# A change to a kernel

A Trainium2 kernel in Tile. Each change is traced through the code before it is run; then its result is given, and at the end why.

## The inputs

From the reference program:

~~~python
D_MODEL = 2048
BATCH = 1
SEQ = 256
DEPTH = 1
SB_HEADS = 8
SB_HEAD_DIM = 128
SB_WIDTH = SB_HEADS * SB_HEAD_DIM
SB_BLOCK = 128
SSD_D_INNER = 2048
SSD_HEAD_DIM = 64
SSD_HEADS = SSD_D_INNER // SSD_HEAD_DIM
SSD_GROUPS = 8
SSD_HEADS_PER_GROUP = SSD_HEADS // SSD_GROUPS
SSD_STATE = 128
SSD_CONV = 4
SSD_CHUNK = 256
SSD_CONV_CH = SSD_D_INNER + 2 * SSD_GROUPS * SSD_STATE
MEM_LEN = 256
MEM_HEADS = 4
MEM_HEAD_DIM = 256
MEM_WIDTH = MEM_HEADS * MEM_HEAD_DIM
N_BRANCHES = 3
NORM_EPS = 1e-6
IN_SPLITS = (SB_WIDTH, SB_WIDTH, SB_WIDTH, SB_WIDTH,
             SSD_D_INNER, SSD_CONV_CH, SSD_HEADS,
             MEM_WIDTH, MEM_WIDTH,
             N_BRANCHES * D_MODEL)
IN_WIDTH = sum(IN_SPLITS)
kernel_name = 'hybrid_stickbreak_ssd_memory_gated'
_drawn_inputs = setup_inputs
def setup_inputs(seed: int = 0) -> dict:
    key = jax.random.key(seed)
    ks = jax.random.split(key, 20)
    def dense(k, fan_in, fan_out):
        return jax.random.normal(k, (DEPTH, fan_in, fan_out), jnp.float32) * fan_in ** -0.5
    def gain(k, dim):
        return 1.0 + 0.02 * jax.random.normal(k, (DEPTH, dim), jnp.float32)
    dt0 = jnp.exp(jax.random.uniform(ks[8], (DEPTH, SSD_HEADS), jnp.float32,
                                     float(np.log(1e-3)), float(np.log(1e-1))))
    dt_bias = dt0 + jnp.log(-jnp.expm1(-dt0))
    a_log = jnp.log(jax.random.uniform(ks[9], (DEPTH, SSD_HEADS), jnp.float32, 1.0, 16.0))
    return {
        'x': jax.random.normal(ks[0], (BATCH, SEQ, D_MODEL), jnp.float32),
        'mem': jax.random.normal(ks[1], (BATCH, MEM_LEN, D_MODEL), jnp.float32),
        'norm_w': gain(ks[2], D_MODEL),
        'mem_norm_w': gain(ks[3], D_MODEL),
        'w_in': dense(ks[4], D_MODEL, IN_WIDTH),
        'b_gate': 0.01 * jax.random.normal(ks[5], (DEPTH, N_BRANCHES * D_MODEL), jnp.float32),
        'conv_w': jax.random.normal(ks[6], (DEPTH, SSD_CONV, SSD_CONV_CH), jnp.float32) * SSD_CONV ** -0.5,
        'conv_b': 0.01 * jax.random.normal(ks[7], (DEPTH, SSD_CONV_CH), jnp.float32),
        'dt_bias': dt_bias,
        'a_log': a_log,
        'd_skip': 1.0 + 0.1 * jax.random.normal(ks[10], (DEPTH, SSD_HEADS), jnp.float32),
        'ssd_norm_w': gain(ks[11], SSD_D_INNER),
        'w_mem_kv': dense(ks[12], D_MODEL, 2 * MEM_WIDTH),
        'w_branch_sb': dense(ks[13], SB_WIDTH, D_MODEL),
        'w_branch_ssd': dense(ks[14], SSD_D_INNER, D_MODEL),
        'w_branch_mem': dense(ks[15], MEM_WIDTH, D_MODEL),
        'w_out': dense(ks[16], D_MODEL, D_MODEL),
        'final_norm_w': 1.0 + 0.02 * jax.random.normal(ks[17], (D_MODEL,), jnp.float32),
    }
def setup_inputs(seed=0):
    import zlib
    import numpy as np
    out = dict(_drawn_inputs(seed))
    spreads = {}
    factors = {'norm_w': 3.555,
     'mem_norm_w': 8.0,
     'b_gate': 26.698,
     'conv_b': 58.076,
     'ssd_norm_w': 48.512,
     'final_norm_w': 8.01,
     'd_skip': 8.0}
    for name, (base, spread) in spreads.items():
        noise = np.random.default_rng([zlib.crc32(name.encode()), seed]).standard_normal(out[name].shape)
        drawn = base * np.exp(spread * noise) if base else spread * noise
        out[name] = __import__('jax').numpy.asarray(drawn.astype(out[name].dtype))
    for name, factor in factors.items():
        out[name] = (out[name] * factor).astype(out[name].dtype)
    return out
~~~

## The kernel

This version passes the check below.

~~~python
import math
from collections import deque
from contextlib import ExitStack
import concourse.bass as bass
import concourse.tile as tile
from concourse import mybir
from concourse.masks import make_identity
from concourse._compat import with_exitstack
F32 = mybir.dt.float32
F32R = mybir.dt.float32r
AF = mybir.ActivationFunctionType
ALU = mybir.AluOpType
AX = mybir.AxisListType
P = 128
D = 2048
T = 256
NKT = D // P
GW = 512
KC = 2
EPS = 1e-6
RAWB = 4
WARM = 8
NEG = -1.0e30
SB_HEADS = 8
MEM_HEADS = 4
SSD_GROUPS = 8
SSD_HEADS = 32
C_SBQ, C_SBK, C_SBV, C_SBZ = 0, 1024, 2048, 3072
C_SSDZ, C_XBC, C_DT = 4096, 6144, 10240
C_MEMQ, C_MEMZ, C_GATE = 10272, 11296, 12320
@with_exitstack
def trunk_kernel(
    ctx: ExitStack,
    tc: tile.TileContext,
    x, mem, norm_w, mem_norm_w, w_in, b_gate, conv_w, conv_b, dt_bias, a_log,
    d_skip, ssd_norm_w, w_mem_kv, w_branch_sb, w_branch_ssd, w_branch_mem,
    w_out, final_norm_w, out,
):
    nc = tc.nc
    const = ctx.enter_context(tc.tile_pool(name="const", bufs=1))
    big = ctx.enter_context(tc.tile_pool(name="big", bufs=16))
    stage = ctx.enter_context(tc.tile_pool(name="stage", bufs=3))
    tmp = ctx.enter_context(tc.tile_pool(name="tmp", bufs=2))
    sm = ctx.enter_context(tc.tile_pool(name="sm", bufs=4))
    dram = ctx.enter_context(tc.tile_pool(name="dram", bufs=1, space=bass.MemoryType.DRAM))
    psA = ctx.enter_context(tc.tile_pool(name="psA", bufs=4, space=bass.MemoryType.PSUM))
    psB = ctx.enter_context(tc.tile_pool(name="psB", bufs=4, space=bass.MemoryType.PSUM))
    cnt = [0]
    def nm(s):
        cnt[0] += 1
        return f"{s}_{cnt[0]}"
    def slot(shape, dt=F32, n="slot"):
        return big.tile(shape, dt, tag="slot", name=nm(n))
    def t4(shape, n="t4"):
        return tmp.tile(shape, F32, tag="t4", name=nm(n), bufs=3)
    def ta(shape, n):
        return tmp.tile(shape, F32, tag="ta", name=nm(n), bufs=3)
    def tb(shape, n, dt=F32):
        return tmp.tile(shape, dt, tag="tb", name=nm(n), bufs=4)
    def tq(shape, n):
        return tmp.tile(shape, F32, tag="tq", name=nm(n), bufs=2)
    def small(shape, n="small"):
        return sm.tile(shape, F32, tag="small", name=nm(n), bufs=12)
    def bank(shape, n="bank"):
        return psB.tile(shape, F32, tag="bank", name=nm(n))
    pinned = [True]
    def pin(ins):
        return tc.keep_in_program_order(ins) if pinned[0] else ins
    memw = const.tile([P, 16], F32, name="memw")
    vecs = const.tile([P, 64], F32, name="vecs")
    convw = const.tile([P, 4, 32], F32, name="convw")
    normw, ssdw, convb = vecs[:, 0:16], vecs[:, 16:32], vecs[:, 32:64]
    vrows_m = tb([16, P], "vrows_m")
    nc.scalar.dma_start(vrows_m, mem_norm_w.rearrange("(r c) -> r c", c=P))
    ones = const.tile([P, P], F32, name="ones")
    nc.gpsimd.memset(ones, 1.0)
    ident = const.tile([P, P], F32, name="ident")
    make_identity(nc, ident)
    mhalf = const.tile([P, 2], F32, name="mhalf")
    nc.gpsimd.memset(mhalf, -0.5)
    fold = const.tile([64, 32], F32, name="fold")
    nc.gpsimd.tensor_tensor(fold, ident[0:64, 0:32], ident[0:64, 32:64], ALU.add)
    warm = bank([P, P], "warm")
    for _ in range(WARM):
        nc.tensor.matmul(warm, ones, ones, start=True, stop=True)
    vp = bank([P, 16], "vp")
    pin(nc.tensor.transpose(vp, vrows_m, ident[0:16, 0:16]))
    pin(nc.vector.tensor_copy(memw, vp))
    upper = const.tile([P, P], F32, name="upper")
    nc.gpsimd.affine_select(out=upper, in_=ones, compare_op=ALU.is_gt, fill=0.0,
                            base=0, pattern=[[-1, P]], channel_multiplier=1)
    lower = const.tile([P, P], F32, name="lower")
    nc.gpsimd.affine_select(out=lower, in_=ones, compare_op=ALU.is_ge, fill=0.0,
                            base=0, pattern=[[1, P]], channel_multiplier=-1)
    smask = const.tile([P, 3, P], F32, name="smask")
    nc.gpsimd.memset(smask, 0.0)
    for i in (0, 2):
        nc.gpsimd.affine_select(out=smask[:, i], in_=smask[:, 1], compare_op=ALU.is_gt,
                                fill=NEG, base=0, pattern=[[1, P]], channel_multiplier=-1)
    dmask = const.tile([P, P], F32, name="dmask")
    nc.gpsimd.affine_select(out=dmask, in_=smask[:, 1], compare_op=ALU.is_ge,
                            fill=NEG, base=0, pattern=[[1, P]], channel_multiplier=-1)
    hrow = const.tile([P, 3, SSD_HEADS], F32, name="hrow")
    dtb, arow, drow = hrow[:, 0], hrow[:, 1], hrow[:, 2]
    rs_mem = const.tile([P, 2], F32, name="rs_mem")
    rs_x = const.tile([P, 2], F32, name="rs_x")
    rbc_m = const.tile([P, T], F32, name="rbc_m")
    rbc_x = const.tile([P, T], F32, name="rbc_x")
    dts = const.tile([P, 2, SSD_HEADS], F32, name="dts")
    nac = const.tile([P, 2, SSD_HEADS], F32, name="nac")
    edge = const.tile([P, 2, SSD_HEADS], F32, name="edge")
    def rsqrt_mean(dst, ss, n, k):
        m = small([P, k], "ms")
        nc.gpsimd.tensor_scalar(m, ss, 1.0 / n, EPS, ALU.mult, ALU.add)
        nc.gpsimd.tensor_tensor(dst, m, mhalf[:, 0:k], ALU.pow)
    def split(hi, lo, src, scale=None):
        h32 = hi.bitcast(F32)
        if scale is None:
            pin(nc.scalar.activation(hi, src, AF.Copy))
            pin(nc.vector.tensor_tensor(lo, src, h32, ALU.subtract))
        else:
            pin(nc.scalar.activation(hi, src, AF.Copy, scale=scale))
            pin(nc.vector.scalar_tensor_tensor(lo, src, scale, h32, ALU.mult, ALU.subtract))
    class Cols:
        def __init__(self, nk, n):
            self.hi = [slot([P, 8, T], F32R, n + "h") for _ in range(nk // 8)]
            self.lo = [slot([P, 8, T], F32R, n + "l") for _ in range(nk // 8)]
        def at(self, kt):
            return self.hi[kt // 8][:, kt % 8], self.lo[kt // 8][:, kt % 8]
    lanes = [deque(), deque()]
    post = deque()
    turn = [0]
    def advance(lane):
        while lane:
            try:
                next(lane[0])
                return
            except StopIteration:
                lane.popleft()
    def pump():
        turn[0] += 1
        if post:
            post.popleft()()
        advance(lanes[turn[0] % 2])
    def drain():
        while lanes[0] or lanes[1] or post:
            pump()
    def load_chunk(w, c0, width, k0, kc):
        raw = stage.tile([P, kc, width], F32, tag="raw", name=nm("raw"), bufs=RAWB)
        nc.sync.dma_start(
            raw, w[k0 * P:(k0 + kc) * P, c0:c0 + width].rearrange("(k p) n -> p k n", p=P))
        return raw
    def gemm(lhs, nk, w, c0, evac, cols=False, before=None, pumps=True,
             sizes=None):
        acc = [psA.tile([P, GW], F32, tag="acc", name=nm("acc")) for _ in range(2)]
        k0 = 0
        for kc in sizes or [KC] * (nk // KC):
            raw = load_chunk(w, c0, GW, k0, kc)
            if before is not None:
                before(k0)
            wh = stage.tile([P, kc, GW], F32R, tag="wh", name=nm("wh"))
            wl = stage.tile([P, kc, GW], F32R, tag="wl", name=nm("wl"))
            split(wh, wl, raw)
            for j in range(kc):
                kt = k0 + j
                lh, ll = lhs.at(kt)
                first, last = kt == 0, kt == nk - 1
                if cols:
                    for b in range(4):
                        a = acc[b // 2][:, (b % 2) * T:(b % 2 + 1) * T]
                        bs = slice(b * P, (b + 1) * P)
                        nc.tensor.matmul(a, wh[:, j, bs], lh, start=first and b % 2 == 0,
                                         stop=False, skip_group_check=True)
                        nc.tensor.matmul(a, wh[:, j, bs], ll, start=False, stop=False,
                                         skip_group_check=True)
                        nc.tensor.matmul(a, wl[:, j, bs], lh, start=False, stop=last,
                                         skip_group_check=True)
                    continue
                for t in range(2):
                    a = acc[t]
                    tt = slice(t * P, (t + 1) * P)
                    nc.tensor.matmul(a, lh[:, tt], wh[:, j], start=first, stop=False)
                    nc.tensor.matmul(a, lh[:, tt], wl[:, j], start=False, stop=False)
                    nc.tensor.matmul(a, ll[:, tt], wh[:, j], start=False, stop=last)
            k0 += kc
            if pumps:
                pump()
        if cols:
            acc = [a.rearrange("p (b t) -> p b t", t=T) for a in acc]
        evac(acc)
    def to_cols(dst, b0, scale):
        def evac(acc):
            for pr in range(2):
                nc.vector.tensor_tensor(dst[:, b0 + 2 * pr:b0 + 2 * pr + 2], acc[pr],
                                        scale.unsqueeze(1).to_broadcast([P, 2, T]), ALU.mult)
        return evac
    def spread(dst, rs):
        dg = tq([P, 2, P], "dg")
        ps = bank([P, T], "rbc")
        for t in range(2):
            nc.vector.tensor_scalar(dg[:, t], ident, rs[:, t:t + 1], None, ALU.mult)
            nc.tensor.matmul(ps[:, t * P:(t + 1) * P], ones, dg[:, t], start=True, stop=True)
        nc.vector.tensor_copy(dst, ps)
    def to_split_cols(dst, b0, scale):
        def evac(acc):
            for pr in range(2):
                u = tq([P, 2, T], "u")
                nc.vector.tensor_tensor(u, acc[pr], scale.unsqueeze(1).to_broadcast([P, 2, T]),
                                        ALU.mult)
                bs = slice(b0 + 2 * pr, b0 + 2 * pr + 2)
                split(dst.hi[0][:, bs], dst.lo[0][:, bs], u)
        return evac
    def to_split_rows(hi, lo, c0, scales):
        def evac(acc):
            for t in range(2):
                split(hi[:, t, c0:c0 + GW], lo[:, t, c0:c0 + GW], acc[t],
                      scale=scales[:, t:t + 1])
        return evac
    def to_rows(dst, c0, scales):
        def evac(acc):
            for t in range(2):
                nc.scalar.activation(dst[:, t, c0:c0 + GW], acc[t], AF.Copy,
                                     scale=scales[:, t:t + 1])
        return evac
    def load_rows(src, n):
        rows = [slot([P, D], F32, n) for _ in range(2)]
        def part(c0, c1):
            for t in range(2):
                nc.sync.dma_start(rows[t][:, c0:c1], src[t * P:(t + 1) * P, c0:c1])
        return rows, part
    def rows_to_cols(rows, dst, w, k0):
        ps = bank([P, 2, T], "xt")
        for j in range(2):
            for t in range(2):
                nc.tensor.transpose(ps[:, j, t * P:(t + 1) * P],
                                    rows[t][:, (k0 + j) * P:(k0 + j + 1) * P], ident)
        for j in range(2):
            hi, lo = dst.at(k0 + j)
            split(hi, lo, ps[:, j], scale=w[:, k0 + j:k0 + j + 1])
    def row_squares(rows, ss, q):
        for t in range(2):
            junk = tq([P, 512], "junk")
            pin(nc.scalar.activation(junk, rows[t][:, q * 512:(q + 1) * 512], AF.Square,
                                     accum_out=ss[:, t, q:q + 1]))
    def row_scales(dst, ss):
        s1 = small([P, 2], "s1")
        pin(nc.vector.tensor_reduce(s1, ss, AX.X, ALU.add))
        rsqrt_mean(dst, s1, D, 2)
    memT = Cols(NKT, "memT")
    hT = Cols(NKT, "hT")
    mrows, mload = load_rows(mem, "mrows")
    xrows, xload = load_rows(x, "xrows")
    ss_m = const.tile([P, 2, 4], F32, name="ss_m")
    ss_x = const.tile([P, 2, 4], F32, name="ss_x")
    kT = Cols(8, "kT")
    vh = slot([P, 2, 1024], F32R, "vh")
    vl = slot([P, 2, 1024], F32R, "vl")
    def before0(k0):
        if k0 % 2:
            return
        if k0 == 0:
            mload(2 * P, 4 * P)
            mload(4 * P, 8 * P)
        elif k0 in (2, 4):
            mload((k0 + 2) * 2 * P, (k0 + 4) * 2 * P)
        rows_to_cols(mrows, memT, memw, k0)
        if k0 >= 8:
            row_squares(mrows, ss_m, (k0 - 8) // 2)
        if k0 == 14:
            row_scales(rs_mem, ss_m)
    def x_steps():
        ps = bank([P, P], "cwp")
        vrows_a = tb([P, P], "vrows_a")
        vrows_b = tb([64, P], "vrows_b")
        nc.scalar.dma_start(vrows_b[0:16], norm_w.rearrange("(r c) -> r c", c=P))
        nc.scalar.dma_start(vrows_b[16:32], ssd_norm_w.rearrange("(r c) -> r c", c=P))
        nc.scalar.dma_start(vrows_b[32:64], conv_b.rearrange("(r c) -> r c", c=P))
        nc.scalar.dma_start(vrows_a, conv_w.rearrange("j (r c) -> (j r) c", c=P))
        for i, v in enumerate((dt_bias, a_log, d_skip)):
            nc.scalar.dma_start(hrow[:, i], v.partition_broadcast(P))
        yield
        nc.tensor.transpose(ps, vrows_a, ident)
        nc.vector.tensor_copy(convw.rearrange("p a b -> p (a b)"), ps)
        ps = bank([P, 64], "vecp")
        nc.tensor.transpose(ps, vrows_b, ident[0:64, 0:64])
        nc.vector.tensor_copy(vecs, ps)
        spread(rbc_m, rs_mem)
        yield
        for k0 in range(0, NKT, 2):
            rows_to_cols(xrows, hT, normw, k0)
            if k0 >= 8:
                row_squares(xrows, ss_x, (k0 - 8) // 2)
            yield
        row_scales(rs_x, ss_x)
        spread(rbc_x, rs_x)
    mload(0, 2 * P)
    gemm(memT, NKT, w_mem_kv, 1024, to_split_rows(vh, vl, 0, rs_mem), before=before0,
         pumps=False, sizes=[1, 1] + [2] * 7)
    pinned[0] = False
    for q in range(4):
        xload(q * 512, (q + 1) * 512)
    lanes[0].append(x_steps())
    gemm(memT, NKT, w_mem_kv, 1024 + GW, to_split_rows(vh, vl, GW, rs_mem))
    for g in range(2):
        gemm(memT, NKT, w_mem_kv, g * GW, to_split_cols(kT, 4 * g, rbc_m), cols=True)
    drain()
    wdt = tb([P, NKT, SSD_HEADS], "wdt")
    nc.sync.dma_start(wdt, w_in[:, C_DT:C_DT + SSD_HEADS].rearrange("(k p) n -> p k n", p=P))
    wd2 = tmp.tile([P, NKT, 2, SSD_HEADS], F32R, tag="t4", name=nm("wd2"), bufs=3)
    split(wd2[:, :, 0], wd2[:, :, 1], wdt)
    qM = Cols(8, "qM")
    zM = slot([P, 8, T], F32, "zM")
    zS = slot([P, 8, T], F32, "zS")
    for g in range(2):
        gemm(hT, NKT, w_in, C_MEMQ + g * GW, to_split_cols(qM, 4 * g, rbc_x), cols=True)
    for dst, c0 in ((zM, C_MEMZ), (zS, C_SBZ)):
        for g in range(2):
            gemm(hT, NKT, w_in, c0 + g * GW, to_cols(dst, 4 * g, rbc_x), cols=True)
    for z in (zM, zS):
        for q in range(2):
            ins = nc.scalar.activation(z[:, 4 * q:4 * q + 4], z[:, 4 * q:4 * q + 4], AF.Silu)
    with tc.issue_after(ins.ins):
        explog = nc.scalar.preload_act_table_set("natural_log_exp_and_others")
    oM = Cols(8, "oM")
    def mem_head(h):
        lg = bank([P, 2, T], "mlg")
        for t in range(2):
            for d in range(2):
                qh, ql = (a[:, t * P:(t + 1) * P] for a in qM.at(2 * h + d))
                kh, kl = kT.at(2 * h + d)
                nc.tensor.matmul(lg[:, t], qh, kh, start=(d == 0), stop=False)
                nc.tensor.matmul(lg[:, t], qh, kl, start=False, stop=False)
                nc.tensor.matmul(lg[:, t], ql, kh, start=False, stop=(d == 1))
        yield
        mx = small([P, 2], "mx")
        nc.vector.tensor_reduce(mx, lg, AX.X, ALU.max)
        nmx = small([P, 2], "nmx")
        nc.vector.tensor_scalar(nmx, mx, -1.0 / 16.0, None, ALU.mult)
        pr = ta([P, 2, T], "mpr")
        sums = small([P, 2], "sums")
        with tc.issue_after(explog.ins):
            for t in range(2):
                nc.scalar.activation(pr[:, t], lg[:, t], AF.Exp, bias=nmx[:, t:t + 1],
                                     scale=1.0 / 16.0, accum_out=sums[:, t:t + 1])
        rec = small([P, 2], "rec")
        nc.vector.reciprocal(rec, sums)
        for t in range(2):
            nc.vector.tensor_scalar(pr[:, t], pr[:, t], rec[:, t:t + 1], None, ALU.mult)
        yield
        pp = bank([P, 2, T], "mpp")
        for m in range(2):
            for t in range(2):
                nc.tensor.transpose(pp[:, m, t * P:(t + 1) * P], pr[:, t, m * P:(m + 1) * P],
                                    ident)
        ph = tb([P, 2, T], "mph", F32R)
        pl = tb([P, 2, T], "mpl", F32R)
        split(ph, pl, pp)
        yield
        po = bank([P, 2, T], "mpo")
        for d in range(2):
            for m in range(2):
                cs = slice(h * T + d * P, h * T + (d + 1) * P)
                nc.tensor.matmul(po[:, d], vh[:, m, cs], ph[:, m], start=(m == 0), stop=False)
                nc.tensor.matmul(po[:, d], vh[:, m, cs], pl[:, m], start=False, stop=False)
                nc.tensor.matmul(po[:, d], vl[:, m, cs], ph[:, m], start=False, stop=(m == 1))
        yield
        o = tq([P, 2, T], "mo")
        nc.vector.tensor_tensor(o, po, zM[:, 2 * h:2 * h + 2], ALU.mult)
        split(oM.hi[0][:, 2 * h:2 * h + 2], oM.lo[0][:, 2 * h:2 * h + 2], o)
        yield
    acT = dram.tile([SSD_HEADS, T], F32, name="acT")
    def dt_steps():
        acc = bank([64, T], "dtp")
        for kt in range(NKT):
            for i, part in enumerate(hT.at(kt)):
                nc.tensor.matmul(acc, wd2[:, kt].rearrange("p a b -> p (a b)"), part,
                                 start=(kt + i == 0), stop=(kt == NKT - 1 and i == 1))
            if kt % 4 == 3:
                yield
        dT = tq([64, T], "dT")
        nc.vector.tensor_tensor(dT, acc, rbc_x[0:64], ALU.mult)
        yield
        acc = bank([P, 2, SSD_HEADS], "dtr")
        for t in range(2):
            nc.tensor.matmul(acc[:, t], dT[:, t * P:(t + 1) * P], fold, start=True, stop=True)
        yield
        w = t4([P, 8, 2, SSD_HEADS], "dtw")
        xv, ab, den, r, z, po, adt = (w[:, i] for i in range(7))
        nc.vector.tensor_tensor(xv, acc, dtb.unsqueeze(1).to_broadcast([P, 2, SSD_HEADS]),
                                ALU.add)
        av = w[:, 7, 0]
        nc.scalar.activation(ab, xv, AF.Abs)
        with tc.issue_after(explog.ins):
            nc.scalar.activation(ab, ab, AF.Exp, scale=-1.0)
            nc.scalar.activation(av, arow, AF.Exp)
        yield
        nc.vector.tensor_scalar(den, ab, 2.0, None, ALU.add)
        nc.vector.reciprocal(r, den)
        nc.vector.tensor_tensor(r, r, ab, ALU.mult)
        nc.vector.tensor_tensor(z, r, r, ALU.mult)
        nc.vector.tensor_scalar(po, z, 2.0 / 19.0, 2.0 / 17.0, ALU.mult, ALU.add)
        for k in range(15, 0, -2):
            nc.vector.tensor_tensor(po, po, z, ALU.mult)
            nc.vector.tensor_scalar(po, po, 2.0 / k, None, ALU.add)
            if k % 4 == 3:
                yield
        nc.vector.tensor_tensor(po, po, r, ALU.mult)
        nc.vector.scalar_tensor_tensor(dts.rearrange("p a b -> p (a b)"),
                                       xv.rearrange("p a b -> p (a b)"), 0.0,
                                       po.rearrange("p a b -> p (a b)"), ALU.max, ALU.add)
        nc.vector.tensor_tensor(adt, dts, av.unsqueeze(1).to_broadcast([P, 2, SSD_HEADS]),
                                ALU.mult)
        yield
        ps = bank([P, 3, SSD_HEADS], "acps")
        nc.tensor.matmul(ps[:, 0], lower, adt[:, 0], start=True, stop=True)
        nc.tensor.matmul(ps[:, 1], lower, adt[:, 1], start=True, stop=True)
        nc.tensor.matmul(ps[:, 2], ones, adt[:, 0], start=True, stop=True)
        nc.vector.tensor_copy(nac, ps[:, 0:2])
        nc.vector.tensor_tensor(edge[:, 0], nac[:, 0], ps[:, 2], ALU.subtract)
        nc.vector.tensor_scalar(edge[:, 1], nac[:, 1], -1.0, None, ALU.mult)
        with tc.issue_after(explog.ins):
            nc.scalar.activation(edge, edge, AF.Exp)
        yield
        pt = bank([SSD_HEADS, T], "act")
        for t in range(2):
            nc.tensor.transpose(pt[:, t * P:(t + 1) * P], nac[:, t], ident)
        at = tq([SSD_HEADS, T], "at")
        nc.vector.tensor_scalar(at, pt, -1.0, None, ALU.mult)
        nc.scalar.dma_start(acT, at)
        yield
    lanes[0].append(dt_steps())
    for h in range(MEM_HEADS):
        lanes[1 - h % 2].append(mem_head(h))
    qS = slot([P, 8, T], F32, "qS")
    kS = slot([P, 8, T], F32, "kS")
    vS = slot([P, 2, 1024], F32, "vS")
    for g in range(2):
        gemm(hT, NKT, w_in, C_SBQ + g * GW, to_cols(qS, 4 * g, rbc_x), cols=True)
    for g in range(2):
        gemm(hT, NKT, w_in, C_SBK + g * GW, to_cols(kS, 4 * g, rbc_x), cols=True)
    for g in range(2):
        gemm(hT, NKT, w_in, C_SBV + g * GW, to_rows(vS, g * GW, rs_x))
    oS = Cols(8, "oS")
    sb_last = []
    def sb_head(h):
        hs = slice(h * P, (h + 1) * P)
        lg = bank([P, 3 * P], "slg")
        nc.tensor.matmul(lg[:, 0:256], kS[:, h, 0:P], qS[:, h], start=True, stop=True)
        nc.tensor.matmul(lg[:, 256:384], kS[:, h, P:T], qS[:, h, P:T], start=True, stop=True)
        yield
        lm = ta([P, 3 * P], "lm")
        nc.vector.scalar_tensor_tensor(lm, lg, 128.0 ** -0.5,
                                       smask.rearrange("p a b -> p (a b)"), ALU.mult, ALU.add)
        sp = tb([P, 3 * P], "sp")
        nc.scalar.activation(sp, lm, AF.Abs)
        with tc.issue_after(explog.ins):
            nc.scalar.activation(sp, sp, AF.Exp, scale=-1.0)
            nc.scalar.activation(sp, sp, AF.Ln, bias=ones[:, 0:1])
        nc.vector.scalar_tensor_tensor(sp, lm, 0.0, sp, ALU.max, ALU.add)
        nc.gpsimd.tensor_tensor(lm, lm, sp, ALU.subtract)
        yield
        cu = bank([P, 3 * P], "scu")
        nc.tensor.matmul(cu[:, 0:128], upper, sp[:, 0:128], start=True, stop=True)
        nc.tensor.matmul(cu[:, 128:256], upper, sp[:, 128:256], start=True, stop=False)
        nc.tensor.matmul(cu[:, 128:256], ones, sp[:, 256:384], start=False, stop=True)
        nc.tensor.matmul(cu[:, 256:384], upper, sp[:, 256:384], start=True, stop=True)
        yield
        nc.vector.tensor_tensor(lm, lm, cu, ALU.subtract)
        with tc.issue_after(explog.ins):
            sb_last.append(nc.scalar.activation(lm, lm, AF.Exp))
        yield
        po = bank([P, T], "spo")
        nc.tensor.matmul(po, vS[:, 0, hs], lm[:, 0:256], start=True, stop=False,
                         skip_group_check=True)
        nc.tensor.matmul(po[:, P:T], vS[:, 1, hs], lm[:, 256:384], start=False, stop=True,
                         skip_group_check=True)
        yield
        o = tq([P, T], "so")
        nc.vector.tensor_tensor(o, po, zS[:, h], ALU.mult)
        split(oS.hi[0][:, h], oS.lo[0][:, h], o)
        yield
    for h in range(SB_HEADS):
        lanes[h % 2].append(sb_head(h))
    zD = [slot([P, D], F32, "zD") for _ in range(2)]
    def z_evac(c0):
        def evac(acc):
            for t in range(2):
                nc.scalar.activation(zD[t][:, c0:c0 + GW], acc[t], AF.Copy,
                                     scale=rs_x[:, t:t + 1])
        return evac
    for g in range(4):
        gemm(hT, NKT, w_in, C_SSDZ + g * GW, z_evac(g * GW))
    cT = [slot([P, 8, T], F32, "cT") for _ in range(4)]
    def conv_evac(g):
        def evac(acc):
            for pr in range(2):
                u2 = tq([P, 2, T], "cu")
                nc.vector.tensor_tensor(u2, acc[pr], rbc_x.unsqueeze(1).to_broadcast([P, 2, T]),
                                        ALU.mult)
                post.append(lambda pr=pr, u2=u2: taps(u2, g, pr))
        def taps(u2, g, pr):
            for b in range(2):
                i = 4 * g + 2 * pr + b
                u = u2[:, b]
                a = cT[i // 8][:, i % 8]
                nc.scalar.activation(a, u, AF.Identity, bias=convb[:, i:i + 1],
                                     scale=convw[:, 3, i:i + 1])
                for s in range(1, 4):
                    nc.vector.scalar_tensor_tensor(a[:, s:T], u[:, 0:T - s],
                                                   convw[:, 3 - s, i:i + 1], a[:, s:T],
                                                   ALU.mult, ALU.add)
        return evac
    def silu(a):
        while len(sb_last) < SB_HEADS:
            yield
        with tc.issue_after(sb_last[-1].ins):
            nc.scalar.activation(a, a, AF.Silu)
        yield
    for i, g in enumerate((4, 5, 6, 7, 0, 1, 2, 3)):
        gemm(hT, NKT, w_in, C_XBC + g * GW, conv_evac(g), cols=True)
        if i < 4:
            lanes[i % 2].append(silu(zD[i // 2][:, (i % 2) * 1024:(i % 2 + 1) * 1024]))
    while post:
        pump()
    for g in (4, 5, 6, 7, 0, 1, 2, 3):
        lanes[g % 2].append(silu(cT[g // 2][:, 4 * (g % 2):4 * (g % 2) + 4]))
    oD = []
    def ssd_group(g):
        heads = slice(4 * g, 4 * g + 4)
        cs = slice(g * T, (g + 1) * T)
        xp = bank([P, 2, T], "xp")
        for b in range(2):
            i = 2 * g + b
            for t in range(2):
                nc.tensor.transpose(xp[:, t, b * P:(b + 1) * P],
                                    cT[i // 8][:, i % 8, t * P:(t + 1) * P], ident)
        d = t4([P, 4, 2, P], "dec")
        nc.sync.dma_start(d.rearrange("p h q t -> p h (q t)"), acT[heads].partition_broadcast(P))
        yield
        xn = tb([P, 2, T], "xn")
        nc.scalar.activation(xn, xp, AF.Copy)
        xs = tb([P, 2, T], "xs")
        xe = tq([P, 3, P], "xe")
        by_head = lambda a: a.rearrange("p (h c) -> p h c", c=64)
        wide = lambda a: a[:, heads].unsqueeze(2).to_broadcast([P, 4, 64])
        xoff = xe[:, 0:2].rearrange("p a b -> p (a b)")
        for t in range(2):
            nc.gpsimd.tensor_tensor(by_head(xs[:, t]), by_head(xn[:, t]), wide(dts[:, t]),
                                    ALU.mult)
            nc.gpsimd.tensor_tensor(by_head(xn[:, t]), by_head(xn[:, t]), wide(drow), ALU.mult)
        nc.gpsimd.tensor_tensor(by_head(xoff), by_head(xs[:, 0]), wide(edge[:, 0]), ALU.mult)
        d8 = d.rearrange("p h q t -> p (h q) t")
        nc.gpsimd.tensor_tensor(d8, d8, dmask.unsqueeze(1).to_broadcast([P, 8, P]), ALU.add)
        cb = bank([P, 4, P], "cb")
        bT, cTT = cT[2], cT[3]
        nc.tensor.matmul(cb[:, 0:2], bT[:, g, 0:P], cTT[:, g], start=True, stop=True)
        nc.tensor.matmul(cb[:, 2], bT[:, g, P:T], cTT[:, g, P:T], start=True, stop=True)
        yield
        nc.scalar.activation(xe[:, 2], cb[:, 1], AF.Copy)
        for e in range(4):
            for q in range(2):
                nc.scalar.activation(d[:, e, q], d[:, e, q], AF.Exp,
                                     bias=nac[:, q, 4 * g + e:4 * g + e + 1])
        nc.vector.tensor_tensor(d, d, cb[:, 0:3:2].unsqueeze(1).to_broadcast([P, 4, 2, P]),
                                ALU.mult)
        yield
        y = bank([P, 2, T], "y")
        for e in range(4):
            xc = slice(e * 64, (e + 1) * 64)
            for q in range(2):
                nc.tensor.matmul(y[:, q, xc], d[:, e, q], xs[:, q, xc], start=True, stop=True)
        off = bank([P, T], "off")
        nc.tensor.matmul(off, xe[:, 2], xoff, start=True, stop=True)
        yield
        nc.vector.tensor_tensor(by_head(xoff), by_head(off), wide(edge[:, 1]), ALU.mult)
        nc.gpsimd.tensor_tensor(xn[:, 1], xn[:, 1], xoff, ALU.add)
        nc.vector.tensor_tensor(xn, y, xn, ALU.add)
        ss = small([P, 2], "gss")
        for t in range(2):
            nc.gpsimd.tensor_tensor(xn[:, t], xn[:, t], zD[t][:, cs], ALU.mult)
            nc.scalar.activation(xs[:, t], xn[:, t], AF.Square, accum_out=ss[:, t:t + 1])
        rs = small([P, 2], "grs")
        rsqrt_mean(rs, ss, T, 2)
        for t in range(2):
            nc.scalar.activation(zD[t][:, cs], xn[:, t], AF.Copy, scale=rs[:, t:t + 1])
        yield
    def ssd_cols(g):
        if not oD:
            oD.append(Cols(NKT, "oD"))
        ot = bank([P, 2, T], "dot")
        for b in range(2):
            c = (2 * g + b) * P
            for t in range(2):
                nc.tensor.transpose(ot[:, b, t * P:(t + 1) * P], zD[t][:, c:c + P], ident)
        for b in range(2):
            hi, lo = oD[0].at(2 * g + b)
            split(hi, lo, ot[:, b], scale=ssdw[:, 2 * g + b:2 * g + b + 1])
        yield
    for i in range(SSD_GROUPS):
        lanes[i % 2].append(ssd_group(i))
    for i in range(SSD_GROUPS):
        lanes[i % 2].append(ssd_cols(i))
    merged = [slot([P, D], F32, "merged") for _ in range(2)]
    mT = []
    def merged_cols(k0):
        ps = bank([P, 2, T], "mt")
        for j in range(2):
            for t in range(2):
                nc.tensor.transpose(ps[:, j, t * P:(t + 1) * P],
                                    merged[t][:, (k0 + j) * P:(k0 + j + 1) * P], ident)
        split(mT[0].hi[k0 // 8][:, k0 % 8:k0 % 8 + 2], mT[0].lo[k0 // 8][:, k0 % 8:k0 % 8 + 2],
              ps)
    def gate_evac(c0, sig):
        nc.scalar.dma_start(sig[:, 0], b_gate[c0:c0 + GW].partition_broadcast(P))
        def evac(acc):
            for t in (1, 0):
                nc.vector.scalar_tensor_tensor(sig[:, t], acc[t], rs_x[:, t:t + 1], sig[:, 0],
                                               ALU.mult, ALU.add)
            nc.scalar.activation(sig, sig, AF.Sigmoid)
        return evac
    def branch_evac(br, g, sig):
        cs = slice(g * GW, (g + 1) * GW)
        def evac(acc):
            for t in range(2):
                if br == 0:
                    nc.vector.tensor_tensor(merged[t][:, cs], acc[t], sig[:, t], ALU.mult)
                else:
                    nc.vector.tensor_tensor(sig[:, t], acc[t], sig[:, t], ALU.mult)
                    nc.gpsimd.tensor_tensor(merged[t][:, cs], merged[t][:, cs], sig[:, t],
                                            ALU.add)
            if br == 2:
                post.append(lambda: None)
                for pr in range(2):
                    post.append(lambda pr=pr: merged_cols(4 * g + 2 * pr))
        return evac
    branches = ((4096, oM, 8, w_branch_mem), (0, oS, 8, w_branch_sb), (2048, None, 16, w_branch_ssd))
    for br, (g0, src, nk, wb) in enumerate(branches):
        if br == 2:
            drain()
            mT.append(Cols(NKT, "mT"))
            src = oD[0]
        for g in range(4):
            sig = t4([P, 2, GW], "sig")
            gemm(hT, NKT, w_in, C_GATE + g0 + g * GW, gate_evac(g0 + g * GW, sig))
            gemm(src, nk, wb, g * GW, branch_evac(br, g, sig))
    yo = [slot([P, D], F32, "yo") for _ in range(2)]
    fw = slot([P, D], F32, "fw")
    nc.scalar.dma_start(fw, final_norm_w.partition_broadcast(P))
    ssy = const.tile([P, 2, 5], F32, name="ssy")
    def out_half(t, g, acc, xr, parts=1):
        n = GW // parts
        for i in range(parts):
            cs = slice(g * GW + i * n, g * GW + (i + 1) * n)
            ps = slice(i * n, (i + 1) * n)
            nc.vector.tensor_tensor(yo[t][:, cs], acc[:, ps], xr[:, ps], ALU.add)
            junk = tq([P, n], "junk")
            nc.scalar.activation(junk, yo[t][:, cs], AF.Square,
                                 accum_out=ssy[:, t, g + i:g + i + 1])
        if g < 3:
            cs = slice(g * GW, (g + 1) * GW)
            nc.gpsimd.tensor_tensor(yo[t][:, cs], yo[t][:, cs], fw[:, cs], ALU.mult)
    def x_chunk(g):
        xr = t4([P, 2, GW], "xr")
        nc.scalar.dma_start(
            xr, x[:, g * GW:(g + 1) * GW].rearrange("(t p) n -> p t n", p=P))
        return xr
    def out_evac(g):
        xr = x_chunk(g)
        def evac(acc):
            for t in range(2):
                out_half(t, g, acc[t], xr[:, t])
        return evac
    for g in range(3):
        gemm(mT[0], NKT, w_out, g * GW, out_evac(g))
    g = 3
    xr = x_chunk(g)
    his, los = [], []
    for k0 in range(0, NKT, KC):
        if k0 % 4 == 0:
            his.append(slot([P, 4, GW], F32R, "wlh"))
            los.append(slot([P, 4, GW], F32R, "wll"))
        raw = load_chunk(w_out, g * GW, GW, k0, KC)
        split(his[-1][:, k0 % 4:k0 % 4 + KC], los[-1][:, k0 % 4:k0 % 4 + KC], raw)
    for t in range(2):
        acc = psA.tile([P, GW], F32, tag="acc", name=nm("acc"))
        tt = slice(t * P, (t + 1) * P)
        for kt in range(NKT):
            lh, ll = mT[0].at(kt)
            wh, wl = his[kt // 4][:, kt % 4], los[kt // 4][:, kt % 4]
            nc.tensor.matmul(acc, lh[:, tt], wh, start=(kt == 0), stop=False)
            nc.tensor.matmul(acc, lh[:, tt], wl, start=False, stop=False)
            nc.tensor.matmul(acc, ll[:, tt], wh, start=False, stop=(kt == NKT - 1))
        out_half(t, g, acc, xr[:, t], 2)
        s1 = small([P, 1], "fs")
        nc.vector.tensor_reduce(s1, ssy[:, t], AX.X, ALU.add)
        rs = small([P, 1], "frs")
        rsqrt_mean(rs, s1, D, 1)
        for q in (3, 0, 1, 2):
            cs = slice(q * GW, (q + 1) * GW)
            if q == 3:
                nc.vector.scalar_tensor_tensor(yo[t][:, cs], yo[t][:, cs], rs, fw[:, cs],
                                               ALU.mult, ALU.mult)
            elif q == 1:
                nc.vector.tensor_scalar(yo[t][:, cs], yo[t][:, cs], rs, None, ALU.mult)
            else:
                nc.scalar.activation(yo[t][:, cs], yo[t][:, cs], AF.Copy, scale=rs)
            eng = nc.sync if q % 2 else nc.scalar
            eng.dma_start(out[t * P:(t + 1) * P, cs], yo[t][:, cs])
_INS = ['x', 'mem', 'norm_w', 'mem_norm_w', 'w_in', 'b_gate', 'conv_w', 'conv_b', 'dt_bias',
        'a_log', 'd_skip', 'ssd_norm_w', 'w_mem_kv', 'w_branch_sb', 'w_branch_ssd',
        'w_branch_mem', 'w_out', 'final_norm_w']
_OUT = ((T, D), 'float32')
def kernel(**inputs):
    import numpy as _np
    import concourse.bacc as _bacc
    from concourse.bass_utils import run_bass_kernel_spmd as _run
    nc = _bacc.Bacc("TRN2", target_bir_lowering=False, num_devices=1)
    arrays, args = {}, []
    for name in _INS:
        a = _np.ascontiguousarray(inputs[name])
        if name != 'final_norm_w':
            a = a.reshape(a.shape[1:])
        arrays[f"in_{name}_dram"] = a
        args.append(nc.dram_tensor(f"in_{name}_dram", a.shape, mybir.dt.from_np(a.dtype),
                                   kind="ExternalInput").ap())
    o = nc.dram_tensor("out_0_dram", _OUT[0], F32, kind="ExternalOutput").ap()
    with tile.TileContext(nc) as tc:
        trunk_kernel(tc, *args, o)
    r = _run(nc, [arrays], core_ids=[0])
    return r.results[0]["out_0_dram"].reshape(1, T, D)
~~~

## The check

Each version is built for the chip and then run in the instruction-level simulator with its race detector on. The run must end, and the outputs must be finite and agree with the reference within bounds. A version can fail by a data race, a semaphore race, a deadlock, NaN or inf, wrong values, a read of memory that it has not written, or a refusal by the build. The simulator fills memory that was never written with NaN and refuses most reads of bytes that still belong to an earlier tile. Tile gives a tile its slot at its first write; tiles of one tag take their slots in the order in which the code first writes them, while other ready work may be reordered; a deadlock over slots is found when the kernel is built.

## Change 1, to the kernel above

~~~diff
--- before.py
+++ after.py
@@ -66,6 +66,7 @@
     pinned = [True]
     def pin(ins):
         return tc.keep_in_program_order(ins) if pinned[0] else ins
+    nc.scalar.preload_act_table_set("silu_and_others")
     memw = const.tile([P, 16], F32, name="memw")
     vecs = const.tile([P, 64], F32, name="vecs")
     convw = const.tile([P, 4, 32], F32, name="convw")
@@ -264,20 +265,24 @@
         elif k0 in (2, 4):
             mload((k0 + 2) * 2 * P, (k0 + 4) * 2 * P)
         rows_to_cols(mrows, memT, memw, k0)
-        if k0 >= 8:
-            row_squares(mrows, ss_m, (k0 - 8) // 2)
-        if k0 == 14:
-            row_scales(rs_mem, ss_m)
+    def mem_scales():
+        for q in range(4):
+            row_squares(mrows, ss_m, q)
+            yield
+        row_scales(rs_mem, ss_m)
+        yield
+        done0[0]()
+        yield
     def x_steps():
         ps = bank([P, P], "cwp")
         vrows_a = tb([P, P], "vrows_a")
         vrows_b = tb([64, P], "vrows_b")
-        nc.scalar.dma_start(vrows_b[0:16], norm_w.rearrange("(r c) -> r c", c=P))
-        nc.scalar.dma_start(vrows_b[16:32], ssd_norm_w.rearrange("(r c) -> r c", c=P))
-        nc.scalar.dma_start(vrows_b[32:64], conv_b.rearrange("(r c) -> r c", c=P))
-        nc.scalar.dma_start(vrows_a, conv_w.rearrange("j (r c) -> (j r) c", c=P))
+        nc.sync.dma_start(vrows_b[0:16], norm_w.rearrange("(r c) -> r c", c=P))
+        nc.sync.dma_start(vrows_b[16:32], ssd_norm_w.rearrange("(r c) -> r c", c=P))
+        nc.sync.dma_start(vrows_b[32:64], conv_b.rearrange("(r c) -> r c", c=P))
+        nc.sync.dma_start(vrows_a, conv_w.rearrange("j (r c) -> (j r) c", c=P))
         for i, v in enumerate((dt_bias, a_log, d_skip)):
-            nc.scalar.dma_start(hrow[:, i], v.partition_broadcast(P))
+            nc.sync.dma_start(hrow[:, i], v.partition_broadcast(P))
         yield
         nc.tensor.transpose(ps, vrows_a, ident)
         nc.vector.tensor_copy(convw.rearrange("p a b -> p (a b)"), ps)
@@ -294,13 +299,19 @@
         row_scales(rs_x, ss_x)
         spread(rbc_x, rs_x)
     mload(0, 2 * P)
-    gemm(memT, NKT, w_mem_kv, 1024, to_split_rows(vh, vl, 0, rs_mem), before=before0,
-         pumps=False, sizes=[1, 1] + [2] * 7)
+    done0 = [None]
+    def later(acc):
+        done0[0] = lambda: to_split_rows(vh, vl, 0, rs_mem)(acc)
+    gemm(memT, NKT, w_mem_kv, 1024, later, before=before0, pumps=False,
+         sizes=[1, 1] + [2] * 7)
     pinned[0] = False
     for q in range(4):
         xload(q * 512, (q + 1) * 512)
+    lanes[1].append(mem_scales())
     lanes[0].append(x_steps())
     gemm(memT, NKT, w_mem_kv, 1024 + GW, to_split_rows(vh, vl, GW, rs_mem))
+    while lanes[1]:
+        pump()
     for g in range(2):
         gemm(memT, NKT, w_mem_kv, g * GW, to_split_cols(kT, 4 * g, rbc_m), cols=True)
     drain()
@@ -497,18 +508,16 @@
                 u2 = tq([P, 2, T], "cu")
                 nc.vector.tensor_tensor(u2, acc[pr], rbc_x.unsqueeze(1).to_broadcast([P, 2, T]),
                                         ALU.mult)
-                post.append(lambda pr=pr, u2=u2: taps(u2, g, pr))
-        def taps(u2, g, pr):
-            for b in range(2):
-                i = 4 * g + 2 * pr + b
-                u = u2[:, b]
-                a = cT[i // 8][:, i % 8]
-                nc.scalar.activation(a, u, AF.Identity, bias=convb[:, i:i + 1],
-                                     scale=convw[:, 3, i:i + 1])
-                for s in range(1, 4):
-                    nc.vector.scalar_tensor_tensor(a[:, s:T], u[:, 0:T - s],
-                                                   convw[:, 3 - s, i:i + 1], a[:, s:T],
-                                                   ALU.mult, ALU.add)
+                for b in range(2):
+                    post.append(lambda i=4 * g + 2 * pr + b, u=u2[:, b]: taps(u, i))
+        def taps(u, i):
+            a = cT[i // 8][:, i % 8]
+            nc.scalar.activation(a, u, AF.Identity, bias=convb[:, i:i + 1],
+                                 scale=convw[:, 3, i:i + 1])
+            for s in range(1, 4):
+                nc.vector.scalar_tensor_tensor(a[:, s:T], u[:, 0:T - s],
+                                               convw[:, 3 - s, i:i + 1], a[:, s:T],
+                                               ALU.mult, ALU.add)
         return evac
     def silu(a):
         while len(sb_last) < SB_HEADS:
@@ -551,16 +560,18 @@
         nc.gpsimd.tensor_tensor(by_head(xoff), by_head(xs[:, 0]), wide(edge[:, 0]), ALU.mult)
         d8 = d.rearrange("p h q t -> p (h q) t")
         nc.gpsimd.tensor_tensor(d8, d8, dmask.unsqueeze(1).to_broadcast([P, 8, P]), ALU.add)
+        for q in range(2):
+            nc.gpsimd.tensor_tensor(d[:, :, q], d[:, :, q],
+                                    nac[:, q, heads].unsqueeze(2).to_broadcast([P, 4, P]),
+                                    ALU.add)
         cb = bank([P, 4, P], "cb")
         bT, cTT = cT[2], cT[3]
         nc.tensor.matmul(cb[:, 0:2], bT[:, g, 0:P], cTT[:, g], start=True, stop=True)
         nc.tensor.matmul(cb[:, 2], bT[:, g, P:T], cTT[:, g, P:T], start=True, stop=True)
         yield
         nc.scalar.activation(xe[:, 2], cb[:, 1], AF.Copy)
-        for e in range(4):
-            for q in range(2):
-                nc.scalar.activation(d[:, e, q], d[:, e, q], AF.Exp,
-                                     bias=nac[:, q, 4 * g + e:4 * g + e + 1])
+        nc.scalar.activation(d, d, AF.Exp)
+        yield
         nc.vector.tensor_tensor(d, d, cb[:, 0:3:2].unsqueeze(1).to_broadcast([P, 4, 2, P]),
                                 ALU.mult)
         yield
@@ -647,18 +658,41 @@
     fw = slot([P, D], F32, "fw")
     nc.scalar.dma_start(fw, final_norm_w.partition_broadcast(P))
     ssy = const.tile([P, 2, 5], F32, name="ssy")
-    def out_half(t, g, acc, xr, parts=1):
-        n = GW // parts
-        for i in range(parts):
-            cs = slice(g * GW + i * n, g * GW + (i + 1) * n)
-            ps = slice(i * n, (i + 1) * n)
+    msy = const.tile([P, 2], F32, name="msy")
+    def out_half(t, g, acc, xr):
+        cs = slice(g * GW, (g + 1) * GW)
+        nc.vector.tensor_tensor(yo[t][:, cs], acc, xr, ALU.add)
+        junk = tq([P, GW], "junk")
+        nc.scalar.activation(junk, yo[t][:, cs], AF.Square, accum_out=ssy[:, t, g:g + 1])
+        nc.gpsimd.tensor_tensor(yo[t][:, cs], yo[t][:, cs], fw[:, cs], ALU.mult)
+        if g == 2:
+            s1 = small([P, 1], "fs")
+            nc.vector.tensor_reduce(s1, ssy[:, t, 0:3], AX.X, ALU.add)
+            nc.vector.tensor_scalar(msy[:, t:t + 1], s1, 1.0 / D, EPS, ALU.mult, ALU.add)
+    def last_half(t, acc, xr):
+        for i in range(2):
+            cs = slice(3 * GW + i * T, 3 * GW + (i + 1) * T)
+            ps = slice(i * T, (i + 1) * T)
             nc.vector.tensor_tensor(yo[t][:, cs], acc[:, ps], xr[:, ps], ALU.add)
-            junk = tq([P, n], "junk")
+            junk = tq([P, T], "junk")
             nc.scalar.activation(junk, yo[t][:, cs], AF.Square,
-                                 accum_out=ssy[:, t, g + i:g + i + 1])
-        if g < 3:
-            cs = slice(g * GW, (g + 1) * GW)
-            nc.gpsimd.tensor_tensor(yo[t][:, cs], yo[t][:, cs], fw[:, cs], ALU.mult)
+                                 accum_out=ssy[:, t, 3 + i:4 + i])
+            nc.gpsimd.tensor_scalar(msy[:, t:t + 1], ssy[:, t, 3 + i:4 + i], 1.0 / D,
+                                    msy[:, t:t + 1], ALU.mult, ALU.add)
+        rs = small([P, 1], "frs")
+        nc.gpsimd.tensor_tensor(rs, msy[:, t:t + 1], mhalf[:, 0:1], ALU.pow)
+        cs = slice(3 * GW, D)
+        nc.vector.tensor_tensor(yo[t][:, cs], yo[t][:, cs], fw[:, cs], ALU.mult)
+        for c0, c1, eng, dma in ((0, 512, nc.vector, nc.sync), (512, 896, nc.scalar, nc.scalar),
+                                 (896, 1408, nc.vector, nc.sync),
+                                 (1408, 1664, nc.scalar, nc.scalar),
+                                 (1664, 2048, nc.vector, nc.sync)):
+            o = yo[t][:, c0:c1]
+            if eng is nc.vector:
+                eng.tensor_scalar(o, o, rs, None, ALU.mult)
+            else:
+                eng.activation(o, o, AF.Copy, scale=rs)
+            dma.dma_start(out[t * P:(t + 1) * P, c0:c1], o)
     def x_chunk(g):
         xr = t4([P, 2, GW], "xr")
         nc.scalar.dma_start(
@@ -690,22 +724,7 @@
             nc.tensor.matmul(acc, lh[:, tt], wh, start=(kt == 0), stop=False)
             nc.tensor.matmul(acc, lh[:, tt], wl, start=False, stop=False)
             nc.tensor.matmul(acc, ll[:, tt], wh, start=False, stop=(kt == NKT - 1))
-        out_half(t, g, acc, xr[:, t], 2)
-        s1 = small([P, 1], "fs")
-        nc.vector.tensor_reduce(s1, ssy[:, t], AX.X, ALU.add)
-        rs = small([P, 1], "frs")
-        rsqrt_mean(rs, s1, D, 1)
-        for q in (3, 0, 1, 2):
-            cs = slice(q * GW, (q + 1) * GW)
-            if q == 3:
-                nc.vector.scalar_tensor_tensor(yo[t][:, cs], yo[t][:, cs], rs, fw[:, cs],
-                                               ALU.mult, ALU.mult)
-            elif q == 1:
-                nc.vector.tensor_scalar(yo[t][:, cs], yo[t][:, cs], rs, None, ALU.mult)
-            else:
-                nc.scalar.activation(yo[t][:, cs], yo[t][:, cs], AF.Copy, scale=rs)
-            eng = nc.sync if q % 2 else nc.scalar
-            eng.dma_start(out[t * P:(t + 1) * P, cs], yo[t][:, cs])
+        last_half(t, acc, xr[:, t])
 _INS = ['x', 'mem', 'norm_w', 'mem_norm_w', 'w_in', 'b_gate', 'conv_w', 'conv_b', 'dt_bias',
         'a_log', 'd_skip', 'ssd_norm_w', 'w_mem_kv', 'w_branch_sb', 'w_branch_ssd',
         'w_branch_mem', 'w_out', 'final_norm_w']
~~~

### Trace

1. The diff, hunk by hunk.
   - Top: a ScalarE preload of the table set `"silu_and_others"`.
   - `before0`: the `row_squares`/`row_scales` calls for `mem` leave it. A generator `mem_scales` now writes `ss_m` (four quarters), then `rs_mem`, then calls `done0[0]()`.
   - `x_steps`: seven small loads move from the scalar queue to the sync queue (`vrows_a`, `vrows_b`, `hrow`).
   - First gemm: its evac `later` only stores a closure, so its two `acc` banks stay live. `mem_scales` joins `lanes[1]`, and a `while lanes[1]: pump()` is added after the second gemm.
   - Conv: four posts per evac instead of two, over the `tq` tile `u2`.
   - `ssd_group`: GpSimd adds `nac` into `d`, one `Exp` covers `d`, and there is one more yield.
   - Tail: a `[P, 2]` tile `msy`, a new `last_half`, stores over other column ranges.

2. Preload. The call form is the one already used for `"natural_log_exp_and_others"`. The Trainium skill does not list a set of this exact name, so a small build risk stays open. No data depends on it.

3. Moved producer: who writes `rs_mem` before each read? In the old code `if k0 == 14: row_scales(rs_mem, ss_m)` ran inside the first gemm, so every later reader followed the write. Now the only writer is `row_scales(rs_mem, ss_m)` in `mem_scales`, after four yields: it runs on the fifth advance of `lanes[1]`. `done0[0]()` runs on the sixth.
   The readers traced in that region are `spread(rbc_m, rs_mem)` in `x_steps`, the second gemm's `to_split_rows(vh, vl, GW, rs_mem)`, and the deferred closure.

4. The pumps by hand. The first gemm has `pumps=False`, so `turn[0]` is 0 when the second gemm starts. That gemm uses the default `[KC] * (nk // KC)`: 8 trips, hence 8 pumps. `post` is empty. Each pump increments `turn[0]` and calls `advance(lanes[turn[0] % 2])`.
   - Pump 1 (lane 1): `row_squares` for q = 0.
   - Pump 2 (lane 0): `x_steps` traces its loads and yields.
   - Pump 3 (lane 1): q = 1.
   - Pump 4 (lane 0): the transposes into `convw` and `vecs`, then `spread(rbc_m, rs_mem)`.
   - Pump 5 (lane 1): q = 2.
   - Pump 6 (lane 0): first `rows_to_cols` of `xrows`.
   - Pump 7 (lane 1): q = 3.
   - Pump 8 (lane 0): second `rows_to_cols`.
   Then comes `evac(acc)`. Lane 1 has had exactly four advances, so `row_scales(rs_mem, ss_m)` has not been traced yet.

5. What does pump 4 read? `spread` issues `nc.vector.tensor_scalar(dg[:, t], ident, rs[:, t:t + 1], None, ALU.mult)` with `rs` being `rs_mem`. Its columns come only from the `ALU.pow` in `rsqrt_mean`, which is traced at pump 9 at the earliest. Could the scheduler reorder the write ahead of the read? Dependencies are recorded in code order: the read comes first, so the later write is ordered after it as a write-after-read. Reordering of ready work cannot turn that edge round. No other line fills `rs_mem`: `const.tile([P, 2], F32, name="rs_mem")` has no memset. The scalar operand is therefore never-written memory.

6. The second gemm's evac repeats the fault. After pump 8 it calls `split(..., acc[t], scale=scales[:, t:t + 1])`, which reads `rs_mem` in both the ScalarE `AF.Copy` and the VectorE subtraction. The added `while lanes[1]: pump()` stands after this gemm call, hence after its evac. It gives pumps 9 to 12, with `row_scales` at pump 9 and `done0[0]()` at pump 11: too late for both readers. Only the deferred first-half evac follows the write.
   If the bytes were read all the same, NaN would enter `rbc_m`, `kT`, `vh` and `vl`.

7. PSUM banks of the deferred evac. `psA` has `bufs=4`: two `acc` held by gemm one, two by gemm two. Gemm three requests two more at its first matmul, traced after pump 11 has traced the deferred evac and after gemm two's evac. The count is at most 4, which closes it.

8. Sync-queue loads. Their readers (the transposes in the following advance, and `hrow` later) sit in code after the writes, and Tile places the semaphores. Order on a queue is not relied on. `tb` holds `vrows_a` and `vrows_b` within 4 slots.

9. Conv posts. `u2` takes both `tq` slots, and its four taps now pop over four pumps. Could an `sb_head` tile `so` fall between them? Each sb lane needs 4 × 6 = 24 advances: 16 in the four zD gemms, 4 in conv trip g=4, 4 in trip g=5. The last `so` tiles fall on pumps 7 and 8 of g=5, while the taps of g=4 pop at pumps 1 to 4. They do not interleave. The lambda defaults `i=` and `u=` bind per trip, and `while post: pump()` empties the last four.

10. `ssd_group`. `nac[:, q, heads]` is `[P, 4]`, broadcast to `[P, 4, P]`, matching `d[:, :, q]`; all operands are in SBUF, legal for GpSimd. The sum equals the old `bias=`, and masked entries stay near -1e30. `cb` lives one step longer, but `y` and `off` are allocated after its last reader, so two groups need at most 4 banks.

11. Tail. `msy` is written at g == 2 from `ssy[:, t, 0:3]`, before `last_half` adds columns 3 and 4. The column ranges 0–512, 512–896, 896–1408, 1408–1664 and 1664–2048 cover 2048 once. `fw` multiplies each quarter once: g 0 to 2 in `out_half`, the last in `last_half`. Nothing is left open there.

12. Weighing. The early read of `rs_mem` is fixed by Python's own order: four lane-1 advances against the fifth that is needed. It is met on every schedule, first in `spread` at pump 4 and again in the second gemm's evac. The forecast is a read of never-written memory. NaN would be its consequence if the read were let through, and a complaint by the build about a tile with no write is a lesser possibility.

Verdict before the run: it reads memory that it has not written, or goes out of bounds (chance of passing: 3 in 100).

### Result

The version read memory that it had not written, or went out of bounds.

~~~text
RuntimeError: Attempt to read data for sbuf tensor rs_mem_124 (id: 19) accessed memory that's uninitialized
~~~

## Trying a fix

Steps 4 to 6 found this fault. The message's `rs_mem_124` is `rs_mem`, read before `row_scales(rs_mem, ss_m)` fills it. The repair here is to put that writer within four lane-1 advances and `spread(rbc_m, rs_mem)` behind it.

~~~diff
--- before.py
+++ after.py
@@ -268,7 +268,9 @@
     def mem_scales():
         for q in range(4):
+            if q:
+                yield
             row_squares(mrows, ss_m, q)
-            yield
         row_scales(rs_mem, ss_m)
+        spread(rbc_m, rs_mem)
         yield
         done0[0]()
@@ -290,5 +292,4 @@
         nc.tensor.transpose(ps, vrows_b, ident[0:64, 0:64])
         nc.vector.tensor_copy(vecs, ps)
-        spread(rbc_m, rs_mem)
         yield
         for k0 in range(0, NKT, 2):
~~~

Pump 7 now traces the fourth square, `row_scales` and `spread`, ahead of the second gemm's evac. Pump 9 traces the deferred evac, before gemm three asks for `acc` banks, and `rbc_m` is first read in gemm three's evac. No tile is added, and `dg` and `junk` still pass through two `tq` slots. The remaining risk is a later fault of the change that the first one hid, in the conv posts, `ssd_group` or the tail; counted by hand, their slots fit. Chance of passing: 87 in 100.

The patched version passed the check.

The run confirms the new order in the simulator; the patched version was not run on a chip. The patch cures the fault: both early readers of `rs_mem` now follow its writer. It gives up the separate lane steps for the fourth square, `row_scales` and `spread`. With `row_scales` at pump 7, the `spread` call could instead stand in `x_steps` behind its second `rows_to_cols` call, which pump 8 traces. Behind the whole loop it would be traced at pump 22, after gemm three's evac, which follows pump 19, has read `rbc_m`. No run tested the conv, `ssd_group` or tail hunks alone.

## Why change 1 failed

The deciding rule comes from the code and the language's dependency tracking: a read emitted before its write is ordered before it. The original kernel was protected by `if k0 == 14: row_scales(rs_mem, ss_m)` inside the first gemm.

A chip would be harmed (not run): both readers would scale by whatever those bytes held, because the emitted order is the same there.

The trace in hindsight. The forecast was right, and by the right cause. Steps 3 to 5 decided it, and recounted, these hold.

One false count, in step 6: "It gives pumps 9 to 12". The generator yields once more after `done0[0]()` at pump 11, so `lanes[1]` is emptied only by the StopIteration at pump 13; the loop gives pumps 9 to 13. The finding is unaffected.

Step 2's doubt about `"silu_and_others"` is settled for the builder: the error came from a run, and the patched version keeps that line. The side counts in steps 7, 9, 10 and 11 recount correctly, and the patched version keeps the code of steps 8 to 11, except that `x_steps` loses its `spread`.

To carry over. When a write moves from inline code into a generator or post that is pumped, count the pumps up to each reader, including readers in other generators and in the evac of the same gemm, and compare with the advance that emits the write.
